# A change to a kernel

A Trainium2 kernel in raw Bass. Each change is traced through the code before it is run; then its result is given, and at the end why.

## The inputs

From the reference program:

~~~python
D_MODEL = 1024
BATCH = 1
SEQ = 256
DEPTH = 1
DEC_BATCH = 1
DEC_SEQ = 1024
PAST_LEN = 512
GRID_W = 64
HEAD_DIM = 64
ATTN_HEADS = 8
ATTN_KV_HEADS = 2
ATTN_GROUP = ATTN_HEADS // ATTN_KV_HEADS
ATTN_Q_W = ATTN_HEADS * HEAD_DIM
ATTN_KV_W = ATTN_KV_HEADS * HEAD_DIM
Q_BLOCK = 128
ROPE_THETA = 10000.0
DN_HEADS = 8
DN_DK = 64
DN_DV = 64
DN_K_W = DN_HEADS * DN_DK
DN_V_W = DN_HEADS * DN_DV
DN_DIRS = 2
CONV_W = 3
CONV_CH = 2 * DN_K_W + DN_V_W
CHUNK = 64
N_GROUPS = 4
EXPERTS_PER_GROUP = 4
N_EXPERTS = N_GROUPS * EXPERTS_PER_GROUP
TOP_K_IN_GROUP = 2
D_FF_EXPERT = 256
N_MOD = 6
EPS = 1e-6
IN_SPLITS = (ATTN_Q_W, ATTN_KV_W, ATTN_KV_W, DN_K_W, DN_K_W, DN_V_W,
             DN_DIRS * DN_HEADS, DN_DIRS * DN_HEADS, DN_V_W, D_MODEL, D_MODEL)
IN_W = ATTN_Q_W + 2 * ATTN_KV_W + 2 * DN_K_W + 2 * DN_V_W + 2 * DN_DIRS * DN_HEADS + 2 * D_MODEL
kernel_name = 'hybrid_flow_gqa_deltanet_hmoe_step'
~~~

The reference program's inputs, by name, type and shape:

~~~text
x_prompt: float32 [1, 256, 1024]
x_sample: float32 [1, 1024, 1024]
c: float32 [1, 1024]
cache_attn_k: float32 [1, 1, 2, 512, 64]
cache_attn_v: float32 [1, 1, 2, 512, 64]
state_delta: float32 [1, 1, 2, 8, 64, 64]
c_ctx: float32 [1024]
w_mod: float32 [1, 1024, 6144]
b_mod: float32 [1, 6144]
norm_mix: float32 [1, 1024]
norm_ffn: float32 [1, 1024]
norm_final: float32 [1024]
w_in: float32 [1, 1024, 4896]
q_norm: float32 [1, 64]
k_norm: float32 [1, 64]
conv_w: float32 [1, 3, 1536]
a_log: float32 [1, 2, 8]
dt_bias: float32 [1, 2, 8]
dn_norm: float32 [1, 64]
w_attn_br: float32 [1, 512, 1024]
w_dn_br: float32 [1, 512, 1024]
w_out: float32 [1, 1024, 1024]
w_rg: float32 [1, 1024, 4]
b_rg: float32 [1, 4]
w_re: float32 [1, 1024, 16]
b_re: float32 [1, 16]
w_gate_e: float32 [1, 16, 1024, 256]
w_up_e: float32 [1, 16, 1024, 256]
w_down_e: float32 [1, 16, 256, 1024]
~~~

## The kernel

This version passes the check below. Parts that the changes do not touch are left out, as marked.

~~~python
from contextlib import ExitStack
import itertools
import numpy as np
import concourse.bass as bass
from concourse import mybir
F32 = mybir.dt.float32
I32 = mybir.dt.int32
U32 = mybir.dt.uint32
ALU = mybir.AluOpType
ACT = mybir.ActivationFunctionType
AX = mybir.AxisListType
P = 128
# ... lines 13 to 15 left out
T = CTX + LAT
NT = T // P
GROUPS = [(0, 256), (256, 512), (768, 512)]
HD = 64
NH, NKV = 8, 2
C = 64
NCH = T // C
CTX_CH, LAT_CH = CTX // C, LAT // C
PAIRS = 8
EPS = 1e-6
NE, FF = 16, 256
SLOTS = 128
MT = HT = 2 * T // SLOTS + NE - 1
RING_AT = (0, 6144, 12288, 20992)
RING_E = len(RING_AT)
COL = dict(aq=0, ak=512, av=640, dq=768, dk=1280, dv=1792, ba=2304, dgate=2336, gattn=2848, gdn=3872)
NW = 6
LEVELS = (4, 5)
def shape_constants():
    part, free = np.arange(P), np.arange(P)
    half, t = part // C, part % C
    same = (half[:, None] == half[None, :]).astype(np.float32)
    j = np.arange(C)
    upto = [t[:, None] <= j[None, :], t[:, None] >= j[None, :]]
    after_bd = [(t[:, None] > t[None, :]) * same, (t[:, None] < t[None, :]) * same]
    level = []
    for l in LEVELS:
        for d in range(2):
            b = 1 << l
            r, c = t[:, None] // b, j[None, :] // b
            lo, hi = (c, r) if d == 0 else (r, c)
            level.append((hi == lo + 1) & (lo % 2 == 0))
    eye = (t[:, None] == j[None, :]).astype(np.float32)
    rot = np.zeros((P, P), np.float32)
    for m in range(P):
        if m % 32 < 16:
            rot[m + 16, m] = -1.0
# ... lines 53 to 59 stand in the diff
    at = [RING_AT[e % RING_E] for e in range(NE)]
    rows = [np.arange(T // SLOTS) * float(SLOTS), np.arange(HT), (np.arange(NE)[None, :] < np.arange(NE)[:, None]).ravel(),
            [float(at[e + 1] - at[e]) if e + 1 < NE else 0.0 for e in range(NE)], 128.0 * np.arange(MT + 1), np.arange(P) - 128.0, [4, 3, 2, 1],
            [int(f"{e:04b}"[::-1], 2) for e in range(NE)]]
    row = np.concatenate([np.asarray(r, np.float32) for r in rows])
    return np.broadcast_to(row, (P, row.size)).copy()
def rotary_tables():
    half = HD // 2
    pos = np.arange(LAT)
    inv = np.power(np.float32(10000.0), -np.arange(0, half, 2, dtype=np.float32) / np.float32(half)).astype(np.float32)
    d = np.arange(P) % HD
    where = np.where((d < half)[:, None], (pos // 64)[None, :], (pos % 64)[None, :]).astype(np.float32)
    ang = (where * inv[d % 16][:, None]).astype(np.float32)
    return np.cos(ang).astype(np.float32), np.sin(ang).astype(np.float32)
def build(nc, a, outs):
    ctx = ExitStack()
    with ctx:
# ... lines 77 to 90 left out
        PLANE = C * C + C
        lt_d = nc.dram_tensor("lt_scratch", [T // C, 16 * PLANE], F32).ap()
        tu_d = nc.dram_tensor("tu_scratch", [2, 4, P, 16 * PLANE // P], F32).ap()
        cst = sb("cst", [P, const_np.shape[1]])
        at = [0]
# ... lines 96 to 102 stand in the diff
        eye_st, neg_eye, rot, before, block_dir, minus_half = take(C), take(C), take(P), take(P), take(2), take(2)
        small = sb("small", [P, small_np.shape[1]])
        sat = [0]
# ... lines 106 to 126 left out
        bg = sb("bg", [P, 2, 2, NT, 8])
        bg_st = sb("bg_st", [P, 2, 2, NT, 8])
        S_ctx = sb("S_ctx", [P, PAIRS, C])
# ... lines 130 to 138 left out
        ps = ctx.enter_context(nc.psum_tensor("ps", [P, 8, 512], F32))
# ... lines 140 to 155 left out
        S = {n: sem(n) for n in names}
        counts = {n: 0 for n in names}
        def count(name):
            counts[name] += 1
            return counts[name]
# ... lines 161 to 174 left out
        NA = 5
# ... lines 176 to 202 left out
        dT = R3[:, :].rearrange("p (a t) -> p a t", a=12)
# ... lines 204 to 243 left out
            return TURNS[:v].count(engine)
        CHUNKS = [(s, CTX_CH - 1 - s) for s in range(CTX_CH)] + \
                 [(CTX_CH + s, CTX_CH + LAT_CH - 1 - s) for s in range(LAT_CH)]
# ... lines 247 to 252 stand in the diff
            o = spot[region]
            spot[region] += n
            return {"R4": R4, "R1": R1}[region][:, o:o + n]
        def by_head(x):
            return x.rearrange("p (a c) -> p a c", a=PAIRS)
        la_at, growth_at, tu_at = (6144, 7168, 8192, 9216, 1024), (10240, 10752, 11264, 11776, 4096), (5120, 2048, 3072)
        la = [R4[:, o:o + 1024].rearrange("p (x a c) -> p x a c", x=2, a=PAIRS) for o in la_at]
        growth = [by_head(R4[:, o:o + 512]) for o in growth_at]
        gme = [by_head(R4[:, i * 512:(i + 1) * 512]) for i in range(2)]
        tu = [R4[:, o:o + 1024].rearrange("p (x a c) -> p x a c", x=2, a=PAIRS) for o in tu_at]
        xm = by_head(R4[:, 4608:5120])
# ... lines 264 to 266 left out
        kd, qd, kdec, rv = [by_head(scr(512, "R1")) for _ in range(4)]
# ... lines 268 to 271 left out
        el = mod_row[:, 1, 0:RING * PAIRS].rearrange("p (n a) -> p n a", n=RING)
        def chunk_cols(s, d):
            ch = CHUNKS[s][d]
            return slice(ch * C, (ch + 1) * C)
# ... lines 276 to 278 left out
        def state(s):
            return S_ctx if s < CTX_CH else S_lat
        def first_visit(s):
            return s < CTX_CH // 2 or CTX_CH <= s < CTX_CH + LAT_CH // 2
        def planes_of(x, n, h):
            return bass.AP(x.tensor, (16 * n + 8 * h) * PLANE, [[C, C], [PLANE, 8], [1, C]])
        def blocks_of(x, n):
            return bass.AP(x.tensor, 16 * n * PLANE, [[16 * C + 16, P], [C, 16], [1, 16]])
        def flat(x):
# ... lines 288 to 293 stand in the diff
        osq = [R4[:, 4096 + i * T:4096 + (i + 1) * T] for i in range(2)]
        ors = [R4[:, 6656 + i * T:6656 + (i + 1) * T] for i in range(2)]
        sgd = [R4[:, 9216 + i * 512:9216 + (i + 1) * 512] for i in range(2)]
# ... lines 297 to 310 left out
        gt = R3[:, 14400:14720].rearrange("p (n c) -> p n c", n=NT)
# ... lines 312 to 365 left out
        def _(sp):
# ... lines 367 to 382 left out
            def strip(n):
# ... lines 384 to 386 left out
                if kind == "aq":
                    for g in range(2):
                        col = COL["aq"] + (i + 4 * g) * HD
                        sp.dma_start(w_sb[n % NW][:, :, g * HD:(g + 1) * HD], w_in_v[:, :, col:col + HD]).then_inc(S[f"w_in{n % NW}"], 16)
                else:
                    col = COL[kind] + i * P
# ... lines 393 to 573 left out
        def _(pe):
            mm = nc.tensor.matmul
# ... lines 576 to 593 left out
            def x_turned(n):
                pe.wait_ge(S["xn_ready"], n + 1)
                for h in range(2):
# ... lines 597 to 599 left out
                    for k in range(4):
                        last = turn128(ps[:, 1 + u % 4, k * P:(k + 1) * P], xn[n % 2][:, (4 * h + k) * P:(4 * h + k + 1) * P], ident)
                    last.then_inc(S["xt_done"], 1)
            pe.wait_ge(S["consts_in"], 32)
            for n in range(NX):
                x_turned(n)
                if n == 1:
                    pe.wait_ge(S["cond_in"], 16 * 14)
                    turn128(ps[:, 0, 0:P], prm_rows, ident).then_inc(S["mod_turned"], 1)
            pe.wait_ge(S["dve_once"], 2)
# ... lines 610 to 622 left out
            def ring_free(u):
                if u - 3 > 0:
                    pe.wait_ge(S["gemm_used"], u - 3)
# ... lines 626 to 643 stand in the diff
                for g, (c0, w) in enumerate(GROUPS):
                    u = group(n, g)
                    ring_free(u)
                    for k in range(KD):
# ... lines 648 to 651 left out
                        last = mm(ps[:, u % 4, 0:w], w_sb[n % NW][:, k, :], hT[:, k, c0:c0 + w],
# ... lines 653 to 667 left out
            def ssq(n):
# ... lines 669 to 675 left out
                for g, (c0, w) in enumerate(GROUPS):
                    mm(ps[:, 4 + g, 0:w], same_head, scratch(n)[1][:, c0:c0 + w], start=True, stop=True).then_inc(S["ssq"], 1)
            def rotate(n):
                pe.wait_ge(S["y_ready"], n + 1)
                for g in (1, 2):
                    c0, w = GROUPS[g]
                    mm(ps[:, 4 + g, 0:w], rot, out_of(n)[:, c0:c0 + w], start=True, stop=True).then_inc(S["rot_mm"], 1)
# ... lines 683 to 730 left out
            def scores(i, some):
                qt, h4 = QH[i]
                c0 = keys(qt)[0]
                for j, w in some:
# ... lines 735 to 737 left out
                    for g in range(2):
                        lo = slice(g * HD, (g + 1) * HD)
# ... lines 740 to 758 left out
            def values(i):
# ... lines 760 to 766 left out
                for j in range(nk):
                    for g in range(2):
                        lo = slice(g * HD, (g + 1) * HD)
# ... lines 770 to 772 left out
            def spread(qt):
# ... lines 774 to 776 left out
                for g in range(2):
                    lo = slice(g * HD, (g + 1) * HD)
                    last = mm(ps[lo, 4 + v % 3, :], ones[:, 0:HD], diag[g].rearrange("p a c -> p (a c)"), start=True, stop=True)
# ... lines 780 to 795 left out
            pe.wait_ge(S["arrivals"], 5 * 2)
            tiles(NA, len(TILES))
            pe.wait_ge(S["tile_done"], len(TILES) - 1)
# ... lines 799 to 809 stand in the diff
                now, new, old = 0 <= s < NCK, 0 <= s + AHEAD < NCK, 0 <= s - 1 < NCK
                n = s + AHEAD
                lt = lambda a: la[s % RING][:, 1, a, :]
                t_, u_ = (lambda a: tu[s % 3][:, 0, a, :]), (lambda a: tu[s % 3][:, 1, a, :])
                x_ = lambda a: xm[:, a, :]
                if now:
                    pe.wait_ge(S[f"tu_in{s % 3}"], landed(s, 3, 4))
                    pe.wait_ge(S["la_ready"], s + 1)
                    if s > 0:
                        pe.wait_ge(S["x5_ready"], s)
                    product(2, lt, t_).then_inc(S["x4_mm"], 1)
# ... lines 821 to 823 left out
                        pe.wait_ge(S["la_ready"], n)
                    decays(n, 0)
                if old:
# ... lines 827 to 834 stand in the diff
                        pe.wait_ge(S["u5_ready"], 2 * s)
# ... lines 836 to 856 stand in the diff
                    pe.wait_ge(S["x5_ready"], s + 1)
# ... lines 858 to 874 stand in the diff
                pe.wait_ge(S["osq_ready"], n + 1)
                if n > 0:
                    pe.wait_ge(S["oroot_ready"], 3 * n)
                for g, (c0, w) in enumerate(GROUPS):
                    mm(ps[:, 4 + g, 0:w], same_head, osq[n % 2][:, c0:c0 + w], start=True, stop=True).then_inc(S["ossq_mm"], 1)
            out_ssq(0)
            pe.wait_ge(S["once_in"], 16)
            for n in range(4):
                for g, (c0, w) in enumerate(GROUPS):
# ... lines 884 to 886 left out
                    for k in range(KD):
                        last = mm(ps[:, u % 4, 0:w], dgw[:, k, n * P:(n + 1) * P], hT[:, k, c0:c0 + w], start=(k == 0), stop=(k == KD - 1))
# ... lines 889 to 894 left out
            for u, (c, g) in enumerate(MU):
# ... lines 896 to 993 left out
            for t in range(MT + 1):
                if t < MT:
                    at = pe.value_load(tab_i[0:1, t:t + 1], min_val=0, max_val=RING_AT[-1])
# ... lines 997 to 1013 left out
        def _(act):
# ... lines 1015 to 1071 left out
            def tile(n, first):
# ... lines 1073 to 1085 left out
                if n < NA:
                    for g, (c0, w) in enumerate(GROUPS):
                        o = c0 + 1 if g == 0 else c0 + 3
                        signal = "sq_ready" if g == 2 else "act_chain"
# ... lines 1090 to 1101 left out
            def values_betas(n):
# ... lines 1103 to 1105 left out
                f(ba[:, n, :], ps[:, u % 4, P:160], ACT.Copy).then_inc(S["gemm_used"], 1)
# ... lines 1107 to 1127 left out
            def probs_turned(i, g):
                for j, w in slices(i):
                    v = TURN0[i, g] + j
                    if TURNS[v] == "act":
# ... lines 1132 to 1134 left out
                        f(pT[i % 2][g][:, 4 * j:4 * j + w // P, :].rearrange("p n c -> p (n c)"), ps[:, 4 + v % 3, 0:w], ACT.Copy).then_inc(S["pt_act"], 1)
            for i in range(NQ + 2):
# ... lines 1137 to 1144 left out
                if i >= 2:
# ... lines 1146 to 1149 left out
                    f(ou[qt % 2][:, h4, :], ps[:, 7, h4 * P:(h4 + 1) * P], ACT.Copy).then_inc(S["o_out"], 1)
                if i < NQ:
                    probs(i, 1)
                if i == 12:
                    act.wait_ge(S["dve_once"], 4)
                    f(gt, gt, ACT.Exp, scale=-1.0).then_inc(S["act_chain"], 1)
                    act.wait_ge(S["act_chain"], count("act_chain"))
                    f(gt, gt, ACT.Ln, bias=one_c).then_inc(S["act_chain"], 1)
# ... lines 1158 to 1168 left out
            f(scratch(len(TILES) - 1)[1], scratch(len(TILES) - 1)[2], ACT.Sigmoid).then_inc(S["sigm_ready"], 1)
            for s in range(NCK + 1):
                now, new, old = 0 <= s < NCK, 0 <= s + AHEAD < NCK, 0 <= s - 1 < NCK
# ... lines 1172 to 1197 stand in the diff
                if n - 1 > 0:
                    act.wait_ge(S["ossq_mm"], 3 * (n - 1))
                f(osq[n % 2], oF[:, n, :], ACT.Square).then_inc(S["osq_ready"], 1)
            out_square(0)
            out_square(1)
            for n in range(4):
                if n - 1 > 0:
                    act.wait_ge(S["odn_ready"], n - 1)
                for g, (c0, w) in enumerate(GROUPS):
# ... lines 1207 to 1210 left out
                for g, (c0, w) in enumerate(GROUPS):
# ... lines 1212 to 1218 left out
            for u, (c, g) in enumerate(MU):
# ... lines 1220 to 1228 left out
            for n in range(NT + 1):
                if n > 0:
                    for h in range(2):
# ... lines 1232 to 1235 left out
                        f(h2T[(n - 1) % 2][:, 4 * h:4 * h + 4, :], ps[:, 4 + u % 2, :].rearrange("p (k t) -> p k t", k=4), ACT.Copy).then_inc(S["hst_used"], 1)
                        act.wait_ge(S["hst_used"], count("hst_used"))
                if n < NT:
# ... lines 1239 to 1241 left out
                    f(stat[:, 32 + n:33 + n], stat[:, 32 + n:33 + n], ACT.Sqrt, bias=eps_unit, scale=1.0 / D).then_inc(S["ss_ready"], 1)
                    act.wait_ge(S["ss_ready"], NT + n + 1)
            act.wait_ge(S["dve_once"], 6)
            f(flat(r_e5), flat(r_e5), ACT.Exp).then_inc(S["act_once"], 1)
            act.wait_ge(S["act_once"], count("act_once"))
            def slots_turned(t):
                for h in range(2):
# ... lines 1249 to 1251 left out
                    f(hsT[t % 2][:, 4 * h:4 * h + 4, :], ps[:, h, :].rearrange("p (k t) -> p k t", k=4), ACT.Copy).then_inc(S["hst_used"], 1)
# ... lines 1253 to 1271 left out
        def _(dve):
# ... lines 1273 to 1277 left out
            for col, x in ((0, 1.0), (2, HD * EPS), (3, EPS)):
                signal = "dve_once" if col == 3 else "dve_chain"
# ... lines 1280 to 1282 left out
                v.tensor_tensor(mod[:, f0:f1, :], src.rearrange("p (f c) -> p f c", c=2), bc(b_mod[:, f0:f1].unsqueeze(2), [f1 - f0, 2]), ALU.add).then_inc(S["dve_chain"], 1)
                dve.wait_ge(S["dve_chain"], count("dve_chain"))
            def scale_of(A_, f0, nw):
                v.scalar_tensor_tensor(A_[:], mod[:, f0:f0 + KD, :], 1.0, bc(nw[:].unsqueeze(2), [KD, 2]), ALU.add, ALU.mult).then_inc(S["dve_chain"], 1)
# ... lines 1287 to 1304 left out
                    v.tensor_tensor(cond_s[:], cond_s[:], cond[:], ALU.mult).then_inc(S["dve_once"], 1)
# ... lines 1306 to 1315 left out
            v.tensor_scalar(qk_w[:], qk_w[:], 8.0, None, ALU.mult).then_inc(S["dve_chain"], 1)
            dve.wait_ge(S["dve_chain"], count("dve_chain"))
            v.tensor_scalar(dnn_w[:], dnn_w[:], 8.0, None, ALU.mult).then_inc(S["dve_chain"], 1)
            dve.wait_ge(S["dve_chain"], count("dve_chain"))
            SEG = [(0, 256, 1), (256, 1024, 259)]
            def rows_modulated():
# ... lines 1322 to 1324 left out
                for r, src in enumerate((mod[:, 16:24, :], A2[:], mod[:, 24:32, :], mod[:, 40:48, :])):
                    signal = "mod_ready" if r == 3 else "dve_chain"
                    v.tensor_copy(row_pack[:, 16 * r:16 * r + 16].rearrange("p (c k) -> p k c", c=2), src).then_inc(S[signal], 1)
                    dve.wait_ge(S[signal], 3 if r == 3 else count(signal))
            def norm_tile(n):
# ... lines 1330 to 1335 left out
                for x, (c0, w, o) in enumerate(SEG):
                    signal = "y_ready" if x else "dve_chain"
# ... lines 1338 to 1347 left out
                v.tensor_tensor(y[:, CTX:T], y[:, CTX:T], cos_t, ALU.mult).then_inc(S["dve_chain"], 1)
# ... lines 1349 to 1354 left out
            v.tensor_copy(kT[:, T:T + PAST], ps[:, 2, :]).then_inc(S["dve_chain"], 1)
# ... lines 1356 to 1360 left out
            v.tensor_copy(flat(ktok), ps[:, 3, 0:2 * P]).then_inc(S["dve_once"], 1)
            dve.wait_ge(S["dve_once"], count("dve_once"))
# ... lines 1363 to 1393 left out
            for i in range(NQ + 3):
# ... lines 1395 to 1411 left out
                if i == 10:
                    v.tensor_scalar(zt[:, :, 0:16], ba[:, :, 0:16], -1.0, None, ALU.mult).then_inc(S["dve_chain"], 1)
                    dve.wait_ge(S["dve_chain"], count("dve_chain"))
                    v.tensor_tensor(zt[:, :, 16:32], ba[:, :, 16:32], bc(dt_b[:].unsqueeze(1), [NT, 16]), ALU.add).then_inc(S["dve_chain"], 1)
                    dve.wait_ge(S["dve_chain"], count("dve_chain"))
                    v.scalar_tensor_tensor(gt, zt, -1.0, zt, ALU.mult, ALU.max).then_inc(S["dve_once"], 1)
                    dve.wait_ge(S["dve_once"], count("dve_once"))
                    v.tensor_scalar(zt, zt, 0.0, None, ALU.max).then_inc(S["dve_chain"], 1)
                    dve.wait_ge(S["dve_chain"], count("dve_chain"))
                if i == 14:
                    dve.wait_ge(S["act_once"], 2)
                    v.tensor_tensor(gt, gt, zt, ALU.add).then_inc(S["dve_chain"], 1)
                    dve.wait_ge(S["dve_chain"], count("dve_chain"))
                    v.tensor_scalar(gt[:, :, 0:16], gt[:, :, 0:16], -1.0, None, ALU.mult).then_inc(S["dve_chain"], 1)
                    dve.wait_ge(S["dve_chain"], count("dve_chain"))
# ... lines 1427 to 1437 stand in the diff
            def convolve(n):
                raw, _, tmp, _ = scratch(n)
                ct = TILES.index(("dq", 0))
                dve.wait_ge(S["gemm_used"], group(n, 2) + 1)
                for tap in (1, 0, 2):
                    wc = conv_w[:, n - ct, tap:tap + 1]
                    for x, (c0, w, o) in enumerate(SEG):
                        src = raw[:, o - 1 + tap:o - 1 + tap + w]
                        if tap == 1:
                            v.tensor_scalar(tmp[:, c0:c0 + w], src, wc, None, ALU.mult).then_inc(S["dve_chain"], 1)
                            dve.wait_ge(S["dve_chain"], count("dve_chain"))
                        else:
                            signal = "conv_ready" if tap == 2 and x else "dve_chain"
                            v.scalar_tensor_tensor(tmp[:, c0:c0 + w], src, wc, tmp[:, c0:c0 + w], ALU.mult, ALU.add).then_inc(S[signal], 1)
                            dve.wait_ge(S[signal], count(signal))
# ... lines 1453 to 1469 left out
            def at(x, o, *dims):
                return bass.AP(x.tensor, x.offset + o, [list(x.ap[0])] + [list(d) for d in dims])
            def substitute(i):
                v.tensor_tensor(at(b_tmp, 0, (i * i, 2), (i, i), (1, i)), at(b_inv, 0, (136, 2), (1, i), (16, i)), at(b_turn, i, (136, 2), (0, i), (16, i)), ALU.mult).then_inc(S["dve_chain"], 1)
                dve.wait_ge(S["dve_chain"], count("dve_chain"))
                v.tensor_reduce(at(b_inv, 16 * i, (136, 2), (1, i)), at(b_tmp, 0, (i * i, 2), (i, i), (1, i)), AX.X, ALU.add, negate=True).then_inc(S["dve_chain"], 1)
                dve.wait_ge(S["dve_chain"], count("dve_chain"))
            def corner():
                v.tensor_tensor(at(b_tmp, 0, (64, 8), (8, 8), (1, 8)), at(b_turn, 8, (1, 8), (0, 8), (16, 8)), at(b_inv, 0, (0, 8), (1, 8), (16, 8)), ALU.mult).then_inc(S["dve_chain"], 1)
                dve.wait_ge(S["dve_chain"], count("dve_chain"))
                v.tensor_reduce(at(b_mid, 0, (8, 8), (1, 8)), at(b_tmp, 0, (64, 8), (8, 8), (1, 8)), AX.X, ALU.add).then_inc(S["dve_chain"], 1)
                dve.wait_ge(S["dve_chain"], count("dve_chain"))
                v.tensor_tensor(at(b_tmp, 0, (64, 8), (8, 8), (1, 8)), at(b_inv, 136, (16, 8), (0, 8), (1, 8)), at(b_mid, 0, (0, 8), (1, 8), (8, 8)), ALU.mult).then_inc(S["dve_chain"], 1)
                dve.wait_ge(S["dve_chain"], count("dve_chain"))
                v.tensor_reduce(at(b_inv, 128, (16, 8), (1, 8)), at(b_tmp, 0, (64, 8), (8, 8), (1, 8)), AX.X, ALU.add, negate=True).then_inc(S["dve_chain"], 1)
                dve.wait_ge(S["dve_chain"], count("dve_chain"))
            def base(b, half):
                if half == 0:
                    dve.wait_ge(S["bt_in"], 16 * (b + 1))
                    v.tensor_scalar(b_turn, b_in, block_dir[:, 0:1], None, ALU.mult).then_inc(S["dve_chain"], 1)
                    dve.wait_ge(S["dve_chain"], count("dve_chain"))
                    v.scalar_tensor_tensor(b_turn, b_in.rearrange("p r c -> p c r"), block_dir[:, 1:2], b_turn, ALU.mult, ALU.add).then_inc(S["dve_chain"], 1)
# ... lines 1492 to 1494 left out
                else:
# ... lines 1496 to 1498 left out
                    for x, dst in enumerate((b_t, b_u)):
                        v.tensor_scalar(dst, b_inv, block_dir[:, x:x + 1], None, ALU.mult).then_inc(S["dve_chain"], 1)
                        dve.wait_ge(S["dve_chain"], count("dve_chain"))
                        signal = "base_done" if x else "dve_chain"
                        v.scalar_tensor_tensor(dst, b_inv.rearrange("p r c -> p c r"), block_dir[:, 1 - x:2 - x], dst, ALU.mult, ALU.add).then_inc(S[signal], 1)
                        dve.wait_ge(S[signal], count(signal))
            def matrices(n, bank):
# ... lines 1506 to 1509 left out
                if n - AHEAD > 0:
                    dve.wait_ge(S["av_mm"], n - AHEAD)
                    dve.wait_ge(S["lt_out"], 32 * (n - AHEAD))
                v.tensor_tensor(la[n % RING].rearrange("p x a c -> p a x c"), ps[:, bank:bank + 2, :].rearrange("p b (a x c) -> p (b a) x c", a=4, x=2),
                                gme[n % 2].unsqueeze(2).to_broadcast([P, PAIRS, 2, C]), ALU.mult).then_inc(S["la_ready"], 1)
# ... lines 1515 to 1540 left out
            def masked(out, bank, level):
                v.tensor_tensor(out.rearrange("p (d a) c -> p d a c", d=2), bank8(bank).rearrange("p (d a) c -> p d a c", d=2),
                                levels[:, level].unsqueeze(2).to_broadcast([P, 2, 4, C]), ALU.mult).then_inc(S[("x4_ready", "x5_ready")[level]], 1)
            for s in range(NCK + 1):
                now, new, old = 0 <= s < NCK, 0 <= s + AHEAD < NCK, 0 <= s - 1 < NCK
                n = s + AHEAD
                b = n // 2 - 1 if n >= 2 and n % 2 == 0 and n // 2 - 1 < NCK // 2 else None
                t_, u_ = tu[s % 3][:, 0], tu[s % 3][:, 1]
                if now:
# ... lines 1550 to 1552 left out
                    masked(xm, 2, 0)
                if s == 0:
                    silu(len(TILES) - 1)
                if old:
                    dve.wait_ge(S["kv_mm"], s)
                    dve.wait_ge(S["qs_mm"], s)
                    dve.wait_ge(S["gr_ready"], s)
# ... lines 1560 to 1583 stand in the diff
                    dve.wait_ge(S["u5_mm"], s + 1)
# ... lines 1585 to 1591 stand in the diff
            dve.sem_inc(S["arrivals"], 1)
            dve.wait_ge(S["arrivals"], 5 * 4)
            for n in range(4):
# ... lines 1595 to 1597 left out
                v.scalar_tensor_tensor(odT[:, n, :], oF[:, n, :], dnn_w[:, 0:1], ors[n % 2], ALU.mult, ALU.mult).then_inc(S["odn_ready"], 1)
                dve.wait_ge(S["odn_ready"], count("odn_ready"))
                for g, (c0, w) in enumerate(GROUPS):
# ... lines 1601 to 1604 left out
                    v.tensor_tensor(odT[:, n, c0:c0 + w], odT[:, n, c0:c0 + w], tdg[u % 2][:, 0:w], ALU.mult).then_inc(S["dve_chain"], 1)
# ... lines 1606 to 1608 left out
            for u, (c, g) in enumerate(MU):
# ... lines 1610 to 1612 left out
                    v.tensor_tensor(m1[x][:, 0:w], ps[:, 4 * (u % 2) + 2 + x, 0:w], sg[2 * (u % 2) + x][:, 0:w], ALU.mult).then_inc(S["dve_chain"], 1)
# ... lines 1614 to 1629 left out
                    v.tensor_tensor(x2[:, n, :], ps[:, b:b + 2, :].rearrange("p b c -> p (b c)"), gate_rows[:, ci, :], ALU.mult).then_inc(S["dve_chain"], 1)
# ... lines 1631 to 1645 left out
                    v.scalar_tensor_tensor(h2[n % 2], x2[:, n, :], stat[:, 32 + n:33 + n], h2_rows[:, 0, ci, :], ALU.mult, ALU.mult).then_inc(S["dve_chain"], 1)
# ... lines 1647 to 1650 left out
                v.tensor_reduce(mx, x, AX.X, ALU.max).then_inc(S["dve_chain"], 1)
                dve.wait_ge(S["dve_chain"], count("dve_chain"))
                v.tensor_tensor(oh, x, bc(mx, [NT, 4]), ALU.is_equal).then_inc(S["dve_chain"], 1)
                dve.wait_ge(S["dve_chain"], count("dve_chain"))
                v.tensor_tensor(r_key, oh, bc(first4.unsqueeze(1), [NT, 4]), ALU.mult).then_inc(S["dve_chain"], 1)
                dve.wait_ge(S["dve_chain"], count("dve_chain"))
                v.tensor_reduce(r_seen, r_key, AX.X, ALU.max).then_inc(S["dve_chain"], 1)
                dve.wait_ge(S["dve_chain"], count("dve_chain"))
                v.tensor_tensor(oh, r_key, bc(r_seen, [NT, 4]), ALU.is_equal).then_inc(S["dve_chain"], 1)
# ... lines 1660 to 1665 left out
            v.tensor_tensor(r_e5[:, :, 0:4], lgG, bc(r_gm, [NT, 4]), ALU.subtract).then_inc(S["dve_chain"], 1)
            dve.wait_ge(S["dve_chain"], count("dve_chain"))
            big = r_big.rearrange("p (n e g) -> p n e g", n=NT, e=4)
            v.tensor_tensor(big, lg[:, :, 4:20].rearrange("p n (g e) -> p n e g", g=4), bc(r_ohg.unsqueeze(2), [NT, 4, 4]), ALU.mult).then_inc(S["dve_chain"], 1)
            dve.wait_ge(S["dve_chain"], count("dve_chain"))
            v.tensor_reduce(r_el, big, AX.X, ALU.add).then_inc(S["dve_chain"], 1)
            dve.wait_ge(S["dve_chain"], count("dve_chain"))
            top(r_el, r_m1, r_oh1)
            v.scalar_tensor_tensor(r_el2, r_oh1, -3e38, r_el, ALU.mult, ALU.add).then_inc(S["dve_chain"], 1)
            dve.wait_ge(S["dve_chain"], count("dve_chain"))
            top(r_el2, r_m2, r_oh2)
            v.tensor_tensor(r_e5[:, :, 4:5], r_m2, r_m1, ALU.subtract).then_inc(S["dve_once"], 1)
            dve.wait_ge(S["dve_once"], count("dve_once"))
            for oh, dst in ((r_oh1, m_one), (r_oh2, m_two)):
                v.tensor_tensor(by_group(dst), bc(oh.unsqueeze(2), [NT, 4, 4]), bc(r_ohg.unsqueeze(3), [NT, 4, 4]), ALU.mult).then_inc(S["dve_chain"], 1)
# ... lines 1681 to 1683 left out
            v.tensor_tensor(m_all[:, 0:NT, :], m_one, m_two, ALU.add).then_inc(S["dve_once"], 1)
            dve.wait_ge(S["dve_once"], count("dve_once"))
            v.tensor_copy(tok_f.rearrange("p (k n) -> p k n", k=2), tok_i[:]).then_inc(S["dve_chain"], 1)
            dve.wait_ge(S["dve_chain"], count("dve_chain"))
            v.tensor_scalar(tok_f, tok_f, 1.0, None, ALU.add).then_inc(S["dve_chain"], 1)
            dve.wait_ge(S["dve_chain"], count("dve_chain"))
            v.tensor_scalar(lane_no, tok_f[:, 0:1], -float(P), None, ALU.add).then_inc(S["dve_chain"], 1)
            dve.wait_ge(S["dve_chain"], count("dve_chain"))
            dve.wait_ge(S["act_once"], 3)
            v.tensor_reduce(r_gm, r_e5[:, :, 0:4], AX.X, ALU.add).then_inc(S["dve_chain"], 1)
            dve.wait_ge(S["dve_chain"], count("dve_chain"))
            v.tensor_scalar(r_m1, r_e5[:, :, 4:5], 1.0, None, ALU.add).then_inc(S["dve_chain"], 1)
            dve.wait_ge(S["dve_chain"], count("dve_chain"))
            v.tensor_tensor(r_gm, r_gm, r_m1, ALU.mult).then_inc(S["dve_chain"], 1)
# ... lines 1698 to 1700 left out
            v.tensor_tensor(wts[:, 1].unsqueeze(2), wts[:, 0].unsqueeze(2), r_e5[:, :, 4:5], ALU.mult).then_inc(S["dve_chain"], 1)
# ... lines 1702 to 1705 left out
            v.tensor_tensor(at_least, bc(ps[:, 4, NT * NE:(NT + 1) * NE].unsqueeze(2), [NE, NK]), bc(filled.unsqueeze(1), [NE, NK]), ALU.is_gt).then_inc(S["dve_chain"], 1)
            dve.wait_ge(S["dve_chain"], count("dve_chain"))
            v.tensor_reduce(r_nt, at_least, AX.X, ALU.add).then_inc(S["dve_chain"], 1)
            dve.wait_ge(S["dve_chain"], count("dve_chain"))
            v.tensor_scalar(r_nt, r_nt, 1.0, None, ALU.max).then_inc(S["dve_chain"], 1)
            dve.wait_ge(S["dve_chain"], count("dve_chain"))
            v.tensor_reduce(r_base[:, 0:1], r_nt, AX.X, ALU.add).then_inc(S["dve_chain"], 1)
            dve.wait_ge(S["dve_chain"], count("dve_chain"))
            v.tensor_scalar(r_cmp[:, 0:NE], turn_of, r_base[:, 0:1], float(MT), ALU.add, ALU.is_lt).then_inc(S["dve_chain"], 1)
# ... lines 1715 to 1784 left out
            def slots_gated(t):
                if t > 0:
                    dve.wait_ge(S["ysb_ready"], 2 * t)
                for h in range(2):
                    cols = slice(h * 512, (h + 1) * 512)
# ... lines 1790 to 1813 left out
            for n in range(NT):
                st = stat[:, 48 + n:49 + n]
# ... lines 1816 to 1821 left out
        def _(pool):
# ... lines 1823 to 1864 left out
            for n in range(NA, NA + 2):
                raw = scratch(n)[0]
                for c0, w in ((0, 1), (257, 2), (1283, 1)):
                    signal = "pad_zeroed" if (n, c0) == (NA + 1, 1283) else "pool_chain"
# ... lines 1869 to 1959 left out
~~~

## The check

Each version is built for the chip and then run in the instruction-level simulator with its race detector on. The run must end, and the outputs must be finite and agree with the reference within bounds. A version can fail by a data race, a semaphore race, a deadlock, NaN or inf, wrong values, a read of memory that it has not written, or a refusal by the build. The simulator fills memory that was never written with NaN and refuses most reads of bytes that still belong to an earlier tile. The race detector takes semaphore waits and drains, with what follows from them, as order. Queue order serves between TensorE's matmuls and transposes, except in the row-tile case below; on another engine it does not order a compute instruction's write after an earlier compute instruction's read, whatever the distance. It also counts as data races, when nothing orders them, two engines on one PSUM bank and 32-partition quadrant, reads included; two matmuls from different row tiles of one tiling mode into one bank and quadrant; and two Pool instructions in which different Q7 cores both read or both write the same 16 partitions, the cores being counted from each operand's start partition. A wait on an engine's compute instruction covers its earlier compute instructions. Most reads of SBUF or PSUM bytes last written under another tensor's name are refused, padding included.

## Change 1, to the kernel above

~~~diff
--- before.py
+++ after.py
@@ -53,7 +53,7 @@
         else:
             rot[m - 16, m] = 1.0
     before = (part[:, None] < free[None, :]).astype(np.float32)
-    parts = [np.eye(P), same, np.ones((P, P))] + upto + after_bd + level + [eye, -eye, rot, before, (part[:, None] // 16) % 2 == np.arange(2)[None, :],
+    parts = [np.eye(P), same, 1.0 - same, np.ones((P, P))] + upto + after_bd + level + [eye, -eye, rot, before, (part[:, None] // 16) % 2 == np.arange(2)[None, :],
             -1.0 * ((part[:, None] // 32) % 2 == np.arange(2)[None, :])]
     return np.concatenate([np.asarray(a, np.float32) for a in parts], axis=1)
 def small_constants():
@@ -96,7 +96,7 @@
         def take(n):
             at[0] += n
             return cst[:, at[0] - n:at[0]]
-        ident, same_head, ones = take(P), take(P), take(P)
+        ident, same_head, other_head, ones = take(P), take(P), take(P), take(P)
         upto = take(2 * C).rearrange("p (d c) -> p d c", d=2)
         after_bd = take(2 * P).rearrange("p (d c) -> p d c", d=2)
         levels = take(2 * 2 * C).rearrange("p (l d c) -> p l d c", l=2, d=2)
@@ -247,6 +247,7 @@
         NCK, AHEAD, RING = len(CHUNKS), 4, 5
         LAST = (C - 1, 0)
         CORNER = [(0, 32)] * 4 + [(32, 0)] * 4
+        QUARTERS = [(p + 4 * d, h) for p in range(4) for d in range(2) for h in range(2)]
         oF = R1[:, 0:4 * T].rearrange("p (a t) -> p a t", a=4)
         spot = {"R4": 0, "R1": 4 * T}
         def scr(n, region="R4"):
@@ -288,6 +289,8 @@
             return x.rearrange("p a c -> p (a c)")
         def bank8(i):
             return ps[:, i, :].rearrange("p (a c) -> p a c", a=PAIRS)
+        def by_dir(x):
+            return x.rearrange("p (d a) c -> p d (a c)", d=2)
         odT = R3[:, 0:4 * T].rearrange("p (a t) -> p a t", a=4)
         mT = R3[:, 4 * T:12 * T].rearrange("p (k t) -> p k t", k=KD)
         dgw = R3[:, 4 * T:4 * T + 4096].rearrange("p (k n) -> p k n", k=KD)
@@ -626,18 +629,21 @@
                 if u - 3 - 3 * NA > 0:
                     pe.wait_ge(S["vba_used"], min(u - 3 - 3 * NA, NT))
             halves = [slice(0, C), slice(C, 2 * C)]
+            def across(a, h):
+                return halves[h ^ (a // 4)]
             def decays(n, bank):
                 for d in range(2):
                     mm(ps[:, bank, 256 * d:256 * d + 256], after_bd[:, d, :], flat(gme[n % 2][:, 4 * d:4 * d + 4, :]), start=True, stop=True)
-                mm(ps[:, bank + 1, :], same_head, flat(gme[n % 2]), start=True, stop=True).then_inc(S["decay_mm"], 1)
+                for d, head in enumerate((same_head, other_head)):
+                    last = mm(ps[:, bank + 1, 256 * d:256 * d + 256], head, flat(gme[n % 2][:, 4 * d:4 * d + 4, :]), start=True, stop=True)
+                last.then_inc(S["decay_mm"], 1)
             def grams(n, bank):
                 pe.wait_ge(S["e_ready"], PAIRS * (n + 1))
                 pe.wait_ge(S["gr_ready"], n + 1)
-                for a in range(PAIRS):
-                    p, cols = a % 4, chunk_cols(n, a // 4)
-                    for lo in halves:
-                        last = mm(ps[lo, bank + a // 4, p * P:(p + 1) * P].rearrange("p (x c) -> p x c", x=2), dT[lo, 4 + p, cols],
-                                  dT[lo, p:p + 5:4, cols], start=True, stop=True)
+                for a, h in QUARTERS:
+                    p, cols, lo = a % 4, chunk_cols(n, a // 4), halves[h]
+                    last = mm(ps[across(a, h), bank + a // 4, p * P:(p + 1) * P].rearrange("p (x c) -> p x c", x=2), dT[lo, 4 + p, cols],
+                              dT[lo, p:p + 5:4, cols], start=True, stop=True)
                 last.then_inc(S["gram_mm"], 1)
             def gemm(n):
                 pe.wait_ge(S[f"w_in{n % NW}"], strips_in(n))
@@ -799,11 +805,19 @@
             pe.sem_inc(S["arrivals"], 1)
             pe.wait_ge(S["arrivals"], 5 * 3)
             pe.wait_ge(S["past_in"], 96 + 64 + 1)
-            def product(bank, lhs, rhs, start=True, stop=True, alone=True):
+            def product(bank, lhs, rhs):
                 for a in range(PAIRS):
                     for lo in halves:
-                        last = mm(ps[lo, bank, a * C:(a + 1) * C], lhs(a)[lo], rhs(a)[lo], start=start and (alone or a == 0), stop=stop and (alone or a == PAIRS - 1))
+                        last = mm(ps[lo, bank, a * C:(a + 1) * C], lhs(a)[lo], rhs(a)[lo], start=True, stop=True)
                 return last
+            def split(banks, col, lhs, rhs, to, start=True, stop=True, alone=True):
+                for a, h in QUARTERS:
+                    o = col + (a % 4) * C
+                    last = mm(ps[to(a, h), banks[a // 4], o:o + C], lhs(a)[halves[h]], rhs(a)[halves[h]],
+                              start=start and (alone or a % 4 == 0), stop=stop and (alone or a % 4 == 3))
+                return last
+            def along(a, h):
+                return halves[h]
             def feature(s, x):
                 return lambda a: dT[:, 4 * x + a % 4, chunk_cols(s, a // 4)]
             for s in range(NCK + 1):
@@ -827,8 +841,8 @@
                     pe.wait_ge(S["vn_ready"], s)
                     pe.wait_ge(S["kdec_ready"], PAIRS * s)
                     pe.wait_ge(S["r_ready"], s)
-                    product(6, lambda a: kdec[:, a, :], lambda a: rv[:, a, :]).then_inc(S["kv_mm"], 1)
-                    product(7, lambda a: rv[:, a, :], lambda a: la[(s - 1) % RING][:, 0, a, :], start=False, alone=False).then_inc(S["av_mm"], 1)
+                    split((6, 7), 0, lambda a: rv[:, a, :], lambda a: la[(s - 1) % RING][:, 0, a, :], across, start=False, alone=False).then_inc(S["av_mm"], 1)
+                    split((6, 7), 256, lambda a: kdec[:, a, :], lambda a: rv[:, a, :], across).then_inc(S["kv_mm"], 1)
                 if now:
                     pe.wait_ge(S["x4_ready"], s + 1)
                     if s > 0:
@@ -836,21 +850,21 @@
                     product(3, u_, x_).then_inc(S["t4_mm"], 1)
                     if s > 0:
                         pe.wait_ge(S["u4_ready"], s)
-                    product(4, x_, u_).then_inc(S["u4_mm"], 1)
-                    product(5, feature(s, 1), lambda a: eye_st).then_inc(S["kt_mm"], 1)
+                    product(2, x_, u_).then_inc(S["u4_mm"], 1)
+                    split((4, 5), 0, feature(s, 1), lambda a: eye_st, across).then_inc(S["kt_mm"], 1)
                     if s > 0:
                         pe.wait_ge(S["s_ready"], PAIRS * s)
                     else:
                         pe.wait_ge(S["z_ready"], len(TILES) - NA)
-                    product(6, feature(s, 2), lambda a: neg_eye, stop=False, alone=False)
+                    split((4, 5), 256, feature(s, 2), lambda a: neg_eye, across, stop=False, alone=False)
                     pe.wait_ge(S["t4_ready"], s + 1)
                     for a, (rows, lines) in enumerate(CORNER):
                         for h in (0, C):
-                            last = mm(ps[h + lines:h + lines + 32, 2, a * C + rows:a * C + rows + 32], lt(a)[h + rows:h + rows + 32, lines:lines + 32],
+                            last = mm(ps[h + lines:h + lines + 32, 3, a * C + rows:a * C + rows + 32], lt(a)[h + rows:h + rows + 32, lines:lines + 32],
                                       t_(a)[h + rows:h + rows + 32, rows:rows + 32], start=True, stop=True)
                     last.then_inc(S["x5_mm"], 1)
                     pe.wait_ge(S["kd_ready"], 2 * (s + 1))
-                    product(6, lambda a: kd[:, a, :], lambda a: state(s)[:, a, :], start=False, alone=False).then_inc(S["r_mm"], 1)
+                    split((4, 5), 256, lambda a: kd[:, a, :], lambda a: state(s)[:, a, :], across, start=False, alone=False).then_inc(S["r_mm"], 1)
                 if new:
                     grams(n, 0)
                 if now:
@@ -858,17 +872,17 @@
                     pe.wait_ge(S["u4_ready"], s + 1)
                     for a, (rows, lines) in enumerate(CORNER):
                         for h in (0, C):
-                            last = mm(ps[h + rows:h + rows + 32, 3, a * C + lines:a * C + lines + 32], x_(a)[h + lines:h + lines + 32, rows:rows + 32],
+                            last = mm(ps[h + rows:h + rows + 32, 2, a * C + lines:a * C + lines + 32], x_(a)[h + lines:h + lines + 32, rows:rows + 32],
                                       u_(a)[h + lines:h + lines + 32, lines:lines + 32], start=True, stop=True)
                     last.then_inc(S["u5_mm"], 1)
                     pe.wait_ge(S["qd_ready"], 2 * (s + 1))
                     if s > 0:
                         pe.wait_ge(S["o_used"], 2 * s)
-                    product(7, lambda a: state(s)[:, a, :], lambda a: qd[:, a, :], stop=False, alone=False).then_inc(S["qs_mm"], 1)
+                    split((6, 7), 0, lambda a: state(s)[:, a, :], lambda a: qd[:, a, :], along, stop=False, alone=False).then_inc(S["qs_mm"], 1)
                     pe.wait_ge(S["u5_ready"], 2 * (s + 1))
                     pe.wait_ge(S["r_ready"], s + 1)
                     pe.wait_ge(S["kdec_ready"], PAIRS * (s + 1))
-                    product(5, u_, lambda a: rv[:, a, :]).then_inc(S["vn_mm"], 1)
+                    product(3, u_, lambda a: rv[:, a, :]).then_inc(S["vn_mm"], 1)
             pe.sem_inc(S["arrivals"], 1)
             pe.wait_ge(S["arrivals"], 5 * 4)
             def out_ssq(n):
@@ -1172,26 +1186,22 @@
                 n = s + AHEAD
                 if old:
                     act.wait_ge(S["vn_mm"], s)
-                    f(rv, bank8(5), ACT.Copy).then_inc(S["vn_ready"], 1)
+                    f(rv, bank8(3), ACT.Copy).then_inc(S["vn_ready"], 1)
                 if new:
                     exps(n, 0)
-                if now:
-                    act.wait_ge(S["kt_mm"], s + 1)
-                    act.wait_ge(S["el_ready"], 2 * (s + 1))
-                    if s > 0:
-                        act.wait_ge(S["kv_mm"], s)
-                    for a in range(PAIRS):
-                        f(kdec[:, a, :], ps[:, 5, a * C:(a + 1) * C], ACT.Copy, scale=el[:, s % RING, a:a + 1]).then_inc(S["kdec_ready"], 1)
                 if old and first_visit(s - 1):
-                    act.wait_ge(S["av_mm"], s)
+                    act.wait_ge(S["kv_mm"], s)
                     for d in range(2):
-                        f(oF[:, :, chunk_cols(s - 1, d)], bank8(7)[:, 4 * d:4 * d + 4, :], ACT.Copy).then_inc(S["o_used"], 1)
+                        f(oF[:, :, chunk_cols(s - 1, d)], bank8(6 + d)[:, 0:4, :], ACT.Copy).then_inc(S["o_used"], 1)
                 if now:
                     act.wait_ge(S["r_mm"], s + 1)
                     if s > 0:
                         act.wait_ge(S["kv_mm"], s)
                         act.wait_ge(S["av_mm"], s)
-                    f(rv, bank8(6), ACT.Copy, scale=-1.0).then_inc(S["r_ready"], 1)
+                    f(by_dir(rv), ps[:, 4:6, 256:512], ACT.Copy, scale=-1.0).then_inc(S["r_ready"], 1)
+                    act.wait_ge(S["el_ready"], 2 * (s + 1))
+                    for a in range(PAIRS):
+                        f(kdec[:, a, :], bank8(4 + a // 4)[:, a % 4, :], ACT.Copy, scale=el[:, s % RING, a:a + 1]).then_inc(S["kdec_ready"], 1)
             act.sem_inc(S["arrivals"], 1)
             act.wait_ge(S["arrivals"], 5 * 4)
             def out_square(n):
@@ -1427,11 +1437,13 @@
                     v.scalar_tensor_tensor(gt[:, :, 16:32], gt[:, :, 16:32], -1.0, bc(a_log[:].unsqueeze(1), [NT, 16]), ALU.mult, ALU.mult).then_inc(S["dve_chain"], 1)
                     dve.wait_ge(S["dve_chain"], count("dve_chain"))
                     for h in range(2):
-                        v.tensor_copy(bg[:, 0, h], gt[:, :, 0:16].rearrange("p n (e h) -> p h n e", h=2)[:, h]).then_inc(S["dve_chain"], 1)
-                        dve.wait_ge(S["dve_chain"], count("dve_chain"))
-                        signal = "dve_once" if h else "dve_chain"
-                        v.tensor_copy(bg[:, 1, h], gt[:, :, 16:32].rearrange("p n (e h) -> p h n e", h=2)[:, h]).then_inc(S[signal], 1)
-                        dve.wait_ge(S[signal], count(signal))
+                        for x in range(2):
+                            by_half = gt[:, :, 16 * x:16 * x + 16].rearrange("p n (d a h) -> p d h n a", d=2, h=2)
+                            v.tensor_copy(bg[:, x, h, :, 0:4], by_half[:, 0, h]).then_inc(S["dve_chain"], 1)
+                            dve.wait_ge(S["dve_chain"], count("dve_chain"))
+                            signal = "dve_once" if h and x else "dve_chain"
+                            v.tensor_copy(bg[:, x, h, :, 4:8], by_half[:, 1, 1 - h]).then_inc(S[signal], 1)
+                            dve.wait_ge(S[signal], count(signal))
             dve.sem_inc(S["arrivals"], 1)
             dve.wait_ge(S["arrivals"], 5 * 2)
             dve.wait_ge(S["pad_zeroed"], 1)
@@ -1560,24 +1572,24 @@
                     st, gr = state(s - 1), growth[(s - 1) % RING]
                     for a in range(PAIRS):
                         last = LAST[a // 4]
-                        v.scalar_tensor_tensor(st[:, a, :], st[:, a, :], gr[:, a, last:last + 1], bank8(6)[:, a, :], ALU.mult, ALU.add).then_inc(S["s_ready"], 1)
+                        v.scalar_tensor_tensor(st[:, a, :], st[:, a, :], gr[:, a, last:last + 1], bank8(6 + a // 4)[:, 4 + a % 4, :], ALU.mult, ALU.add).then_inc(S["s_ready"], 1)
                 if now:
                     dve.wait_ge(S["t4_mm"], s + 1)
                     v.tensor_tensor(t_, t_, bank8(3), ALU.subtract).then_inc(S["t4_ready"], 1)
                     dve.wait_ge(S["u4_mm"], s + 1)
-                    v.tensor_tensor(u_, u_, bank8(4), ALU.subtract).then_inc(S["u4_ready"], 1)
+                    v.tensor_tensor(u_, u_, bank8(2), ALU.subtract).then_inc(S["u4_ready"], 1)
                 if old and not first_visit(s - 1):
-                    dve.wait_ge(S["av_mm"], s)
+                    dve.wait_ge(S["kv_mm"], s)
                     if s - 1 > 0:
                         dve.wait_ge(S["o_used"], 2 * (s - 1))
                     for d in range(2):
                         o = oF[:, :, chunk_cols(s - 1, d)]
-                        v.tensor_tensor(o, o, bank8(7)[:, 4 * d:4 * d + 4, :], ALU.add).then_inc(S["o_used"], 1)
+                        v.tensor_tensor(o, o, bank8(6 + d)[:, 0:4, :], ALU.add).then_inc(S["o_used"], 1)
                 if b is not None:
                     base(b, 0)
                 if now:
                     dve.wait_ge(S["x5_mm"], s + 1)
-                    v.tensor_copy(at(xm, 0, (4 * C + 32, 2), (C, 4), (1, 32)), at(bank8(2), 0, (4 * C + 32, 2), (C, 4), (1, 32))).then_inc(S["x5_ready"], 1)
+                    v.tensor_copy(at(xm, 0, (4 * C + 32, 2), (C, 4), (1, 32)), at(bank8(3), 0, (4 * C + 32, 2), (C, 4), (1, 32))).then_inc(S["x5_ready"], 1)
                 if new:
                     matrices(n, 0)
                 if now:
@@ -1585,7 +1597,7 @@
                     for d in range(2):
                         cols = slice(32 - 32 * d, C - 32 * d)
                         u_d = u_[:, 4 * d:4 * d + 4, cols]
-                        v.scalar_tensor_tensor(u_d, bank8(3)[:, 4 * d:4 * d + 4, cols], minus_half[:, d:d + 1], u_d, ALU.mult, ALU.add).then_inc(S["u5_ready"], 1)
+                        v.scalar_tensor_tensor(u_d, bank8(2)[:, 4 * d:4 * d + 4, cols], minus_half[:, d:d + 1], u_d, ALU.mult, ALU.add).then_inc(S["u5_ready"], 1)
                 if b is not None:
                     base(b, 1)
             dve.wait_ge(S["o_used"], 2 * NCK)
~~~

### Trace

**Step 1. The diff in order.**
- Constants: a 128-column block `1.0 - same` is added, and `other_head` is taken between `same_head` and `ones`. `cst` grows by 512 bytes per partition.
- `QUARTERS` gives (a, h) in the order (0,0), (0,1), (4,0), (4,1), (1,0)...
- `by_dir` is a view of `rv`.
- `across(a, h)` swaps the output half for a >= 4.
- `decays`: bank+1 is filled by two matmuls, with `same_head` and `other_head`.
- `grams`: outputs go to `across`.
- `product` loses its flags. `split` and `along` are new.
- PE loop: av moves to banks 6, 7 columns 0:256, and kv to banks 6, 7 columns 256:512. u4 goes 4→2, kt to banks 4, 5 columns 0:256, v and r to banks 4, 5 columns 256:512, x5 2→3, u5 3→2, qs to banks 6, 7 columns 0:256, vn 5→3.
- ACT loop: `rv` reads bank 3, the o copy waits `kv_mm` and reads banks 6, 7, r reads banks 4, 5, and the kdec copies come after r.
- DVE: `bg` is filled with its halves swapped for d=1. The state update, u4, o, x5 and u5 read their new banks.

**Step 2. Constants and views.** The order in `parts` (eye, same, 1-same, ones) matches the `take` order. `other_head` comes in with `cst`, behind `consts_in`. Growth is 512 bytes, and the full SBUF total is not printed. `by_dir(rv)` is [128, 2, 256], equal to the shape of `ps[:, 4:6, 256:512]`. ACT may read PSUM over two banks and write fp32 SBUF.

**Step 3. Do the swapped halves stay consistent?** Take a=4, h=0.
- `grams` reads features of half 0 and writes time rows to half 1, so `la`, and through the DRAM planes `tu`, hold head 0 in half 1.
- `bg[:, x, 1, :, 4:8]` takes `by_half[:, 1, 0]`, which is head 0 for index 1. The mover to `bg_st` is left out; its index h chose the half before.
- `other_head` brings the growth sums back from half 1 to half 0, where the features and the state live.
- kt and v go across, so kdec and `rv` hold head 0 in half 1. kv goes across again from half 1 to half 0, the state's natural place. av takes `rv` and `la` from half 1 to half 0. qs uses `along` from half 0 to half 0, so both add onto the same o.

The algebra agrees. `block_dir` depends on bit 4 of the block partition, which is a//4 whatever the half, so it holds too.

**Step 4. The `bg` signals.** The columns (d a h) equal the old (e h) with e = 4d+a. `dve_once` is raised once, at h=1 and x=1, on the last copy, as often as before. Each copy is waited on, and the total of `dve_once` is unchanged.

**Step 5. Accumulation bits.** In `split` for v, start is true at a%4 == 0: once for each of banks 4 and 5 and each half, before the other columns. Bits are cleared over bank × quadrant, and the finished kt data in columns 0:256 stays. Columns 320 and up find clear bits and overwrite; the kd pass then adds. For qs, (0,h) and (4,h) clear banks 6 and 7, and the later columns overwrite. At the next s av adds at columns 0:256, before kv. kv's starts would clear the o bits, but av has already added. The order av, then kv, is what keeps this right.

**Step 6. Row tiles.** In bank 7, qs sends row half h to output half h, while av and kv send h to 1-h. Does anything separate qs(s-1) from av(s)? av waits `vn_ready >= s`. ACT raises that after `vn_mm`, which PE issued after qs, so yes. For kv(s) against qs(s), `o_used >= 2*s` follows a wait on `kv_mm >= s`. Banks 4 and 5 use `across` alone. In x5 and u5 each quadrant has one 32-row tile. The prologue's `grams` end before `arrivals` 5*3 or a `la_ready` wait; those lines are partly left out.

**Step 7. Banks 2 and 3.** Bank 2: x4 is read by `masked`, and u4 waits `x4_ready >= s+1`. u5 waits `u4_ready >= s+1`. The next x4 follows PE's wait on `u5_ready >= 2*(s+1)` before vn. Bank 3: t4 follows `vn_ready >= s`, x5 follows `t4_ready`, and vn follows the `x5_ready` wait. All reuse is ordered.

**Step 8. Banks 4 and 5.** ACT reads r, then kdec, after `r_mm`; PE writes nothing there until the next kt. PE's vn wait on `kdec_ready >= 8*(s+1)` precedes that kt. DVE no longer touches bank 4. The `kdec` overwrite follows ACT's wait on `kv_mm >= s`.

**Step 9. Banks 6 and 7 at s=1.** PE issues av, then kv with `kv_mm`=1. Two engines then read these banks.
- DVE, under `if old`, has `kv_mm >= 1`, `qs_mm >= 1`, `gr_ready >= 1`, then for a=0..7 reads `bank8(6 + a // 4)[:, 4 + a % 4, :]`: bank 6 four times, bank 7 four times, all 128 partitions.
- ACT, as `first_visit(0)` is true, has `act.wait_ge(S["kv_mm"], s)`, then reads `bank8(6 + d)[:, 0:4, :]`: bank 6 and bank 7, all 128 partitions.

Is ACT held until `s_ready` reaches 8? The o copy has no such wait. The earlier ACT work is the `rv` copy on `vn_mm` and `exps(5, 0)`; the body of `exps` is left out, but its decay matmul is issued before kv and needs no state update. Is DVE held until `o_used` reaches 2? Its printed waits before the update do not name it. PE's `s_ready` wait comes later and guards v and r, so only ACT's `r_mm` wait, after the o copy, inherits it.

Before the change kv sat in bank 6 and av in bank 7, so the two reads never met on a bank. Now columns 0:256 and 256:512 share a bank. The Trainium skill's PSUM page counts ScalarE-read with VectorE-read on one bank × quadrant as a collision even at disjoint columns.

**Step 10. Other visits.** At s=2, 5 and up to 12 the same pair recurs. For non-first visits both reads are on DVE and in its own queue. PE's next writer, qs(s), waits `o_used >= 2*s`, and `s_ready >= 8*s` was waited on earlier, so PE is clear.

**Step 11. Weighing.** The numbers, flags and semaphore counts appear sound, and no cycle of waits shows: PE needs `o_used` only at qs, after `kv_mm`. What remains is the unordered pair of step 9: ACT's o copy and DVE's state update on banks 6 and 7, both released by the same `kv_mm`. It is first met at s=1. The forecast is a PSUM bank conflict reported as a data race; only an unseen wait inside `exps` could remove it.

Verdict before the run: it fails with a data race (chance of passing: 6 in 100).

### Result

The version passed the check. It also gave the right result on a Trainium2 chip.

## Why change 1 passed

A near version failed with a data race:

~~~text
PsumBankConflict: PSUM bank conflict (core 0): Activation READ(ps) and the earlier PE WRITE(ps) both use PSUM bank 5, partitions 0-31, and nothing orders them: the earlier instruction is PE instruction #3010 and engine Activation is only synchronized with PE instructions through #2997.
Prior Instruction I-4630 :  PE Matmult out=[dt.float32@ps_set+3008:[[4096, 64], [1, 64]]] in=[dt.float32@cst_set+1216:[[1540, 64], [1, 64]], dt.float32@R_set+45312:[[46592, 64], [1, 64]]] start_tensor_calc=False stop_tensor_calc=False tile_size=(64, 64) tile_position=(0, 0) 
[cut]
~~~

From that version to this one (the hunks that bear on the fault; 4 others are left out):

~~~diff
--- before.py
+++ after.py
@@ -846,6 +842,6 @@
                     pe.wait_ge(S["kdec_ready"], PAIRS * s)
                     pe.wait_ge(S["r_ready"], s)
-                    split((5, 6), 256, lambda a: kdec[:, a, :], lambda a: rv[:, a, :], across).then_inc(S["kv_mm"], 1)
-                    split((4, 7), 0, lambda a: rv[:, a, :], lambda a: la[(s - 1) % RING][:, 0, a, :], across, start=False, alone=False).then_inc(S["av_mm"], 1)
+                    split((6, 7), 0, lambda a: rv[:, a, :], lambda a: la[(s - 1) % RING][:, 0, a, :], across, start=False, alone=False).then_inc(S["av_mm"], 1)
+                    split((6, 7), 256, lambda a: kdec[:, a, :], lambda a: rv[:, a, :], across).then_inc(S["kv_mm"], 1)
                 if now:
                     pe.wait_ge(S["x4_ready"], s + 1)
@@ -855,19 +851,19 @@
                     if s > 0:
                         pe.wait_ge(S["u4_ready"], s)
-                    split((4, 7), 256, x_, u_, along).then_inc(S["u4_mm"], 1)
-                    split((5, 6), 0, feature(s, 1), lambda a: eye_st, across).then_inc(S["kt_mm"], 1)
+                    product(2, x_, u_).then_inc(S["u4_mm"], 1)
+                    split((4, 5), 0, feature(s, 1), lambda a: eye_st, across).then_inc(S["kt_mm"], 1)
                     if s > 0:
                         pe.wait_ge(S["s_ready"], PAIRS * s)
                     else:
                         pe.wait_ge(S["z_ready"], len(TILES) - NA)
-                    split((5, 6), 256, feature(s, 2), lambda a: neg_eye, across, stop=False, alone=False)
+                    split((4, 5), 256, feature(s, 2), lambda a: neg_eye, across, stop=False, alone=False)
                     pe.wait_ge(S["t4_ready"], s + 1)
                     for a, (rows, lines) in enumerate(CORNER):
                         for h in (0, C):
-                            last = mm(ps[h + lines:h + lines + 32, 2, a * C + rows:a * C + rows + 32], lt(a)[h + rows:h + rows + 32, lines:lines + 32],
+                            last = mm(ps[h + lines:h + lines + 32, 3, a * C + rows:a * C + rows + 32], lt(a)[h + rows:h + rows + 32, lines:lines + 32],
                                       t_(a)[h + rows:h + rows + 32, rows:rows + 32], start=True, stop=True)
                     last.then_inc(S["x5_mm"], 1)
                     pe.wait_ge(S["kd_ready"], 2 * (s + 1))
-                    split((5, 6), 256, lambda a: kd[:, a, :], lambda a: state(s)[:, a, :], across, start=False, alone=False).then_inc(S["r_mm"], 1)
+                    split((4, 5), 256, lambda a: kd[:, a, :], lambda a: state(s)[:, a, :], across, start=False, alone=False).then_inc(S["r_mm"], 1)
                 if new:
                     grams(n, 0)
@@ -1191,18 +1187,11 @@
                 if old:
                     act.wait_ge(S["vn_mm"], s)
-                    f(by_dir(rv), two_banks(5, 1, 0), ACT.Copy).then_inc(S["vn_ready"], 1)
+                    f(rv, bank8(3), ACT.Copy).then_inc(S["vn_ready"], 1)
                 if new:
                     exps(n, 0)
-                if now:
-                    act.wait_ge(S["kt_mm"], s + 1)
-                    act.wait_ge(S["el_ready"], 2 * (s + 1))
-                    if s > 0:
-                        act.wait_ge(S["kv_mm"], s)
-                    for a in range(PAIRS):
-                        f(kdec[:, a, :], ps[:, 5 + a // 4, (a % 4) * C:(a % 4 + 1) * C], ACT.Copy, scale=el[:, s % RING, a:a + 1]).then_inc(S["kdec_ready"], 1)
                 if old and first_visit(s - 1):
-                    act.wait_ge(S["av_mm"], s)
+                    act.wait_ge(S["kv_mm"], s)
                     for d in range(2):
-                        f(oF[:, :, chunk_cols(s - 1, d)], out_of_dir(d), ACT.Copy).then_inc(S["o_used"], 1)
+                        f(oF[:, :, chunk_cols(s - 1, d)], bank8(6 + d)[:, 0:4, :], ACT.Copy).then_inc(S["o_used"], 1)
                 if now:
                     act.wait_ge(S["r_mm"], s + 1)
@@ -1210,5 +1199,8 @@
                         act.wait_ge(S["kv_mm"], s)
                         act.wait_ge(S["av_mm"], s)
-                    f(by_dir(rv), two_banks(5, 1, 256), ACT.Copy, scale=-1.0).then_inc(S["r_ready"], 1)
+                    f(by_dir(rv), ps[:, 4:6, 256:512], ACT.Copy, scale=-1.0).then_inc(S["r_ready"], 1)
+                    act.wait_ge(S["el_ready"], 2 * (s + 1))
+                    for a in range(PAIRS):
+                        f(kdec[:, a, :], bank8(4 + a // 4)[:, a % 4, :], ACT.Copy, scale=el[:, s % RING, a:a + 1]).then_inc(S["kdec_ready"], 1)
             act.sem_inc(S["arrivals"], 1)
             act.wait_ge(S["arrivals"], 5 * 4)
@@ -1581,22 +1573,22 @@
                     for a in range(PAIRS):
                         last = LAST[a // 4]
-                        v.scalar_tensor_tensor(st[:, a, :], st[:, a, :], gr[:, a, last:last + 1], ps[:, 5 + a // 4, 256 + (a % 4) * C:320 + (a % 4) * C], ALU.mult, ALU.add).then_inc(S["s_ready"], 1)
+                        v.scalar_tensor_tensor(st[:, a, :], st[:, a, :], gr[:, a, last:last + 1], bank8(6 + a // 4)[:, 4 + a % 4, :], ALU.mult, ALU.add).then_inc(S["s_ready"], 1)
                 if now:
                     dve.wait_ge(S["t4_mm"], s + 1)
                     v.tensor_tensor(t_, t_, bank8(3), ALU.subtract).then_inc(S["t4_ready"], 1)
                     dve.wait_ge(S["u4_mm"], s + 1)
-                    v.tensor_tensor(by_dir(u_), by_dir(u_), two_banks(4, 3, 256), ALU.subtract).then_inc(S["u4_ready"], 1)
+                    v.tensor_tensor(u_, u_, bank8(2), ALU.subtract).then_inc(S["u4_ready"], 1)
                 if old and not first_visit(s - 1):
-                    dve.wait_ge(S["av_mm"], s)
+                    dve.wait_ge(S["kv_mm"], s)
                     if s - 1 > 0:
                         dve.wait_ge(S["o_used"], 2 * (s - 1))
                     for d in range(2):
                         o = oF[:, :, chunk_cols(s - 1, d)]
-                        v.tensor_tensor(o, o, out_of_dir(d), ALU.add).then_inc(S["o_used"], 1)
+                        v.tensor_tensor(o, o, bank8(6 + d)[:, 0:4, :], ALU.add).then_inc(S["o_used"], 1)
                 if b is not None:
                     base(b, 0)
                 if now:
                     dve.wait_ge(S["x5_mm"], s + 1)
-                    v.tensor_copy(at(xm, 0, (4 * C + 32, 2), (C, 4), (1, 32)), at(bank8(2), 0, (4 * C + 32, 2), (C, 4), (1, 32))).then_inc(S["x5_ready"], 1)
+                    v.tensor_copy(at(xm, 0, (4 * C + 32, 2), (C, 4), (1, 32)), at(bank8(3), 0, (4 * C + 32, 2), (C, 4), (1, 32))).then_inc(S["x5_ready"], 1)
                 if new:
                     matrices(n, 0)
~~~

The easiest break is banks 4 and 5, where kt fills columns 0:256 and v and r fill 256:512. ACT now reaches `kdec` only after `act.wait_ge(S["r_mm"], s + 1)`, which follows all of these matmuls. PE's `kdec_ready` wait before vn keeps the next kt off them.

The near version read kt after `kt_mm`, with no wait on `r_mm`; its other waits, `el_ready` and the earlier `kv_mm`, did not cover the v matmuls. PE #3010 writes `ps_set+3008`, bank 5 column 448, from `cst_set+1216`, which is `neg_eye`. It is the v matmul for a=3, h=0, the 13th of `QUARTERS`, so `kt_mm` fits #2997. The message does not name the ACT instruction, but of the near version's ACT reads of bank 5 shown in the diff only the `kdec` copy stands on `kt_mm`: the `rv` copies wait on `vn_mm` and `r_mm`, which follow the v matmuls.

The second risk is the ACT o copy beside the DVE state update on banks 6 and 7. The update reads `growth[(s - 1) % RING]`, and with `RING` 5 and `AHEAD` 4 that is the slot of n = s + 4. `exps(n, 0)`, most likely its writer, stands before the o copy and so has to follow the update. `NCK` is 20, so `new` holds to s=15, while first visits end at s=12. The wait inside `exps` is not printed; likely it is on `s_ready`. The rule, one bank and quadrant for two engines only if ordered, comes from the check and the PSUM page.

The trace in hindsight. Step 9 went wrong. It dismissed `exps(5, 0)` because "its decay matmul is issued before kv and needs no state update". That looked only at what `exps` reads, not at what it overwrites. At s=1 the slot of n=5 is `growth[0]`, and the state update reads `growth[(s - 1) % RING]`, also `growth[0]`.

The printed code pointed to the writer. The decay sums lie in PSUM, which Pool cannot read. DVE and PE both wait on `gr_ready`, so ACT's `exps` is the natural producer, and a passing kernel must order its overwrite after DVE's read. That puts the update before the later o copy on ACT.

Step 11 then treated the pair as unordered and set the unseen wait aside as a remote exception, though slot reuse called for it. Step 10 repeats the fault for the other first visits. Step 8 was right and closed the hazard that the near version's run shows.

To carry over. When two engines come to share a PSUM bank, check the ring slots that earlier work on each queue overwrites: a write-after-read wait for such a slot may already order the pair. When a finished result shares a bank with a matmul group still being issued, check that its reader waits for the last of that group.
